# A change to a kernel

A Trainium2 kernel in raw Bass. Each change is traced through the code before it is run; then its result is given, and at the end why.

## The inputs

From the reference program:

~~~python
D_MODEL = 2048
BATCH = 1
SEQ = 256
DEPTH = 1
D_MIX = D_MODEL
D_LRU = D_MIX // 2
D_RET = D_MIX - D_LRU
LRU_BLOCKS = 8
LRU_BLOCK_W = D_LRU // LRU_BLOCKS
CONV_W = 4
LRU_C = 8.0
RET_HEADS = 8
RET_HD = D_RET // RET_HEADS
CHUNK = 128
ROPE_BASE = 10000.0
D_FF = ((8 * D_MODEL + 3 * 256 - 1) // (3 * 256)) * 256
EPS = 1e-6
SPLITS = (D_LRU, 2 * D_LRU, 2 * D_LRU + D_RET, 2 * D_LRU + 2 * D_RET, 2 * D_LRU + 3 * D_RET)
D_IN = 2 * D_LRU + 4 * D_RET
GRID_W = 64
CTX_LEN = 256
D_SGU = D_MODEL // 4
SGU_HEADS = 4
SGU_HD = D_SGU // SGU_HEADS
SGU_CHUNK = 128
D_MLSTM = D_MODEL // 2
MLSTM_HEADS = 4
MLSTM_HD = D_MLSTM // MLSTM_HEADS
MLSTM_CHUNK = 128
QK_CONV = 3
D_POOL = D_MODEL // 4
POOL_WINDOWS = (2, 4, 8, 16)
POOL_GC = D_POOL // len(POOL_WINDOWS)
N_GATES = 2 * 2 * MLSTM_HEADS
OFF_U = 0
OFF_V = OFF_U + D_SGU
OFF_P = OFF_V + D_SGU
OFF_Q = OFF_P + D_POOL
OFF_O = OFF_Q + D_MLSTM
OFF_K = OFF_O + D_MLSTM
OFF_VM = OFF_K + D_MLSTM
OFF_G = OFF_VM + D_MLSTM
def setup_inputs(seed=0):
    out = dict(first_inputs(seed))
    for name, value in second_inputs(seed + 1).items():
        if name != "x":
            out[name + "_2"] = value
    return out
def setup_inputs(seed=0):
    import zlib
    import numpy as np
    out = dict(_drawn_inputs(seed))
    spreads = {}
    factors = {'ln1_w': 2.794,
     'conv_b': 3.105,
     'gate_a_b': 64.0,
     'gate_x_b': 55.733,
     'ret_gn_w': 6.287,
     'ln2_w': 3.99,
     'final_norm_w': 2.784,
     'ctx_2': 4.078,
     'c_ctx_2': 4.571,
     'ada_b_2': 2.953,
     'norm_mix_2': 4.089,
     'norm_ffn_2': 18.908,
     'sgu_norm_2': 8.0,
     'sgu_b_2': 4.675,
     'mlstm_norm_2': 42.419,
     'pool_scale_2': 3.384,
     'qk_conv_2': 3.285}
    for name, (base, spread) in spreads.items():
        noise = np.random.default_rng([zlib.crc32(name.encode()), seed]).standard_normal(out[name].shape)
        drawn = base * np.exp(spread * noise) if base else spread * noise
        out[name] = __import__('jax').numpy.asarray(drawn.astype(out[name].dtype))
    for name, factor in factors.items():
        out[name] = (out[name] * factor).astype(out[name].dtype)
    return out
~~~

## The kernel

This version passes the check below. Parts that the changes do not touch are left out, as marked.

~~~python
from contextlib import ExitStack
import numpy as np
import concourse.bass as bass
from concourse import mybir
ALU = mybir.AluOpType
ACT = mybir.ActivationFunctionType
AX = mybir.AxisListType
F32 = mybir.dt.float32
F32R = mybir.dt.float32r
U32 = mybir.dt.uint32
I32 = mybir.dt.int32
P = 128
NB = 2
T = NB * P
D = 2048
KT = D // P
EPS = 1e-6
CW = 512
CK = 4
CPT = KT // CK
SLOTS_W = 4
LEAD = 2
D_LRU = 1024
LB = D_LRU // P
CONV_W = 4
LRU_C = 8.0
HEADS = 8
W_IN_TILES = 6144 // CW
D_FF = 5632
FT = D_FF // CW
C_Q, C_V, C_G = 2048, 4096, 5120
D_SGU = 512
SH = 4
PW = (2, 4, 8, 16)
GRID_W = 64
MH = 4
MD = 256
MKT = MD // P
D_ML = MH * MD
MB = D_ML // P
O_U, O_V, O_P, O_Q, O_O, O_K, O_VM, O_G = 0, 512, 1024, 1536, 2560, 3584, 4608, 5632
W2_TILES = O_G // CW
CTX_TILES = 2 * D_ML // CW
NG = 16
VA = MD + 1
NKEY = 128
PH = 8
TOPK = 16
SLOTS = PH * TOPK
GATH = 8
GSTEP = 2 * GATH
LOWEST = -3.0e38
ADA_TILES = 6 * D // CW
ADA_STEP = 2
OUT_TILES = D // CW
FF_FIRST = "gggg" + "uauauaua" + "aaaa"
FF_STEP = "gggg" + "uauauaua" + "dadadaad"
FF_LAST = "aad" * 4
S_IN = 0
S_OUT = S_IN + W_IN_TILES * CPT
S_FFN = S_OUT + OUT_TILES * CPT
S_STEP = S_FFN + len(FF_FIRST)
S_LAST = S_STEP + (FT - 1) * len(FF_STEP)
S_CTX = S_LAST + len(FF_LAST)
S_IN2 = S_CTX + CTX_TILES * CPT
S_OUT2 = S_IN2 + W2_TILES * CPT
S_WQ = S_OUT2 + OUT_TILES * CPT
NCH = S_WQ + OUT_TILES * CPT
Q_IN = 0
Q_OUT = Q_IN + W_IN_TILES
Q_FFN = Q_OUT + OUT_TILES
Q_CTX = Q_FFN + 2 * FT
Q_IN2 = Q_CTX + CTX_TILES
Q_OUT2 = Q_IN2 + W2_TILES
Q_WQ = Q_OUT2 + OUT_TILES
COL, NCOL = {}, 0
# ... lines 77 to 84 left out
def lin(const, i=None, step=0):
    return const if i is None else i * step + const
def build(nc, a, out, until=99):
    with ExitStack() as ctx:
        sems = {}
        def sem(name):
            if name not in sems:
                sems[name] = ctx.enter_context(nc.semaphore(name))
            return sems[name]
        class Chain:
            def __init__(self, eng, name):
                self.eng, self.sem, self.n = eng, sem(name), 0
            def mark(self, ins):
                self.n += 1
                ins.then_inc(self.sem, 1)
            def sync(self):
                self.eng.wait_ge(self.sem, self.n)
            def __call__(self, ins):
                self.mark(ins)
                self.sync()
# ... lines 105 to 110 left out
        arena = ctx.enter_context(nc.sbuf_tensor("arena", [P, words], F32))
        arena_at = nc.lookup_mloc(arena).addr
        def view(name, where, off, shape, dt=F32):
            return nc.alloc_sbuf_tensor_at(name, [P] + shape, dt, offset=arena_at + 4 * (region[where] + off))
# ... lines 115 to 117 left out
        X = view("X", "X", 0, [NB, D])
        UH = view("UH", "UH", 0, [KT, T], F32R)
        UL = view("UL", "UL", 0, [KT, T], F32R)
        raw = view("raw", "RAW", 0, [SLOTS_W, CK * CW])
        WH = view("WH", "WH", 0, [SLOTS_W, CK * CW], F32R)
        WL = view("WL", "RAW", 0, [SLOTS_W, CK * CW], F32R)
        bank = [ctx.enter_context(nc.psum_tensor(f"bank{i}", [P, CW], F32)) for i in range(8)]
        ACC = [bank[0:2], bank[2:4]]
        DB = bank[4:8]
        ALLB = DB + bank[0:4]
        small_at = [0]
        def tiny(name, shape, dt=F32):
            n = int(np.prod(shape))
            v = view(name, "small", small_at[0], shape, dt)
            small_at[0] += -(-n // 8) * 8
            assert small_at[0] <= 512
            return v
        def col(name, j=0, n=1, rows=P):
            o, w = COL[name]
            assert j + n <= w
            return cols[0:rows, o + j:o + j + n]
# ... lines 139 to 153 left out
        XN = view("XN", "TMP", 0, [NB, D])
# ... lines 155 to 169 left out
        FH = view("FH", "P", 0, [CK, T], F32R)
        FL = view("FL", "P", 1024, [CK, T], F32R)
# ... lines 172 to 176 left out
        def half(j):
            return lambda b: Pin[:, b // 4, 1024 * j + (b % 4) * T:1024 * j + (b % 4 + 1) * T]
        def wide(j):
            return Pin[:, :, 1024 * j:1024 * (j + 1)]
# ... lines 181 to 195 left out
        P2 = view("P2", "P", 0, [NB, O_G])
        XN2 = view("XN2", "P", 0, [NB, D])
        l_pad = view("l_pad", "TMP", 4112, [MB, T + 2])
        l_v1 = view("l_v1", "TMP", 4112, [NB, MH, VA])
# ... lines 200 to 211 left out
        q_tok = view("q_tok", "P", 8192, [NB, D])
        q_t = view("q_t", "P", 4096, [2 * PH, T])
        key_s = view("key_s", "P", 8192, [NB, 2 * PH, NKEY])
        cand = view("cand", "TMP", 0, [PH, TOPK, TOPK])
        hot = view("hot", "TMP", 4096, [PH, TOPK, TOPK])
        top_v = view("top_v", "MISC", 0, [2 * PH, TOPK])
        top_i = view("top_i", "MISC", 256, [2 * PH, TOPK], U32)
        top_f = view("top_f", "MISC", 512, [2 * PH, TOPK])
        best_v = view("best_v", "MISC", 768, [PH, TOPK])
        best_i = view("best_i", "MISC", 896, [PH, TOPK], U32)
        pick_i = view("pick_i", "P", 4096, [SLOTS], U32)
        pick_f = view("pick_f", "P", 4096 + SLOTS, [SLOTS])
        exp_f = [view(f"exp_f{i}", "P", 4096 + SLOTS * (2 + i), [SLOTS]) for i in range(2)]
        soft = view("soft", "P", 4096 + SLOTS * 4, [PH])
        idx = view("idx", "P", 4096 + SLOTS * 5, [NB, SLOTS], U32)
        gate_w = view("gate_w", "P", 4096 + SLOTS * 7, [NB, SLOTS])
        dots = view("dots", "P", 4096 + SLOTS * 9, [NB, SLOTS])
        step_dots = view("step_dots", "P", 4096 + SLOTS * 11, [GSTEP])
        step_idx = view("step_idx", "P", 4096 + SLOTS * 12, [2, GATH], U32)
        v_sum = view("v_sum", "P", 8192, [2, D])
        nfin = view("nfin", "TMP", 0, [D])
        rows_g = view("rows_g", "RAW", 0, [GATH, D])
        gtok = tiny("gtok", [NB, NG])
        m_st = tiny("m_st", [2, 2 * NB + 1])
# ... lines 236 to 240 left out
        def lat_half(o):
            return lambda b: P2[:, b // 4, o + (b % 4) * T:o + (b % 4 + 1) * T]
# ... lines 243 to 265 left out
        def span(n):
            return slice(n * P, (n + 1) * P)
        def scan_ap(x, d, n):
            r = x[:, d, n * P:(n + 1) * P]
            return r if d == 0 else r[:, ::-1]
        def last_of(x, d, n):
            t = (n + 1) * P - 1 if d == 0 else n * P
            return x[:, d, t:t + 1]
        def hdim(x):
            return x[:, :].unsqueeze(2)
        block = ctx.enter_context(nc.Block())
        @block.sync
        def _(sp):
            sp.dma_start(cols[:, 0:NCOL], a["cols"]).then_inc(sem("cols_landed"), 16)
            sp.dma_start(ident[:, :], a["ident"]).then_inc(sem("ident_landed"), 16)
            def load_chunk(c, s):
                sp.dma_start(raw[:, s, :], a["wstream"][c]).then_inc(raw_landed[s], 16)
            for s in range(SLOTS_W):
                load_chunk(s, s)
            loads = [S_OUT, S_OUT, S_FFN, S_CTX, S_IN2, S_IN2, S_OUT2, S_OUT2, NCH, NCH]
            with sp.Fori(1, min(loads[min(until, 9)] + SLOTS_W, NCH) // SLOTS_W) as i:
                for s in range(SLOTS_W):
                    sp.wait_ge(split_used, lin(s + 1 - SLOTS_W, i, SLOTS_W))
# ... lines 289 to 298 left out
        def _(pool):
# ... lines 300 to 320 left out
            if until < 9:
                return
            for table, g0, b in (("u_tab", 0, 0), ("u_tab", SLOTS, 1), ("v_tab", 2 * SLOTS, 0), ("v_tab", 3 * SLOTS, 1)):
                if g0 < 2 * SLOTS:
                    pool.wait_ge(sem("idx_ready"), b + 1)
                with pool.Fori(0, SLOTS // GSTEP) as i:
                    for s in range(GSTEP):
                        if s % GATH == 0:
                            pool.tensor_copy(step_idx[:, s // GATH, :], idx[:, b, bass.ds(lin(s, i, GSTEP), GATH)]).then_inc(
                                sem("step_idx_ready"), 1)
                            pool.wait_ge(sem("step_idx_ready"), lin(g0 // GATH + s // GATH + 1, i, GSTEP // GATH))
                        pool.wait_ge(sem("row_used"), lin(g0 + s + 1, i, GSTEP))
                        pool.sem_inc(sem("gathers"), 1)
                        pool.indirect_dma_start(
                            out=rows_g[:, s % GATH, :], out_offset=None, in_=a[table],
                            in_offset=bass.IndirectOffsetOnAxis(ap=step_idx[:, s // GATH, s % GATH:s % GATH + 1], axis=0),
                        ).then_inc(sem(f"row_landed{s % GATH}"), 16)
        @block.tensor
        def _(pe):
# ... lines 340 to 353 left out
            def tile(n, q, par, i=None, per=0, qper=0):
                pe.wait_ge(acc_free_act, lin(q + 1, i, qper))
                pe.wait_ge(acc_free_dve, lin(q + 1, i, qper))
                for m in range(CPT):
                    products(n + m, ACC[par], m * CK, CK, i, per, UH, UL, first=m == 0, last=m == CPT - 1)
            def linear(n0, q0, tiles):
                with pe.Fori(0, tiles // 2) as i:
                    for par in range(2):
                        tile(n0 + CPT * par, q0 + par, (q0 + par) % 2, i, 2 * CPT, 2)
                if tiles % 2:
                    tile(n0 + CPT * (tiles - 1), q0 + tiles - 1, (q0 + tiles - 1) % 2)
            def turn(src, banks, name, wait=None, per_bank=4):
                for j, bk in enumerate(banks):
                    if wait:
                        wait(j)
                    for m in range(per_bank):
                        mm = pe.transpose(bk[:, m * P:(m + 1) * P], src(j, m), ident[:, :])
                    mm.then_inc(sem(name), 1)
            def norm_turned(rows, call, xn):
                pe.wait_ge(sem("xn_ready"), NB * (rows + 1))
                turn(lambda j, m: xn[:, m % 2, (2 * j + m // 2) * P:(2 * j + m // 2 + 1) * P], ALLB, "xn_turned")
            def u_ready(call):
                pe.wait_ge(sem("u_ready"), KT * (call + 1))
# ... lines 377 to 464 left out
            def turn_ff(i=None, nth=0):
                pe.wait_ge(sem("ff_ready"), lin(nth + 1, i, 1))
                for j in range(2):
                    for m in range(4):
                        k = 2 * j + m // 2
                        mm = pe.transpose(bank[2 + j][:, m * P:(m + 1) * P], ff[:, m % 2, k * P:(k + 1) * P], ident[:, :])
                mm.then_inc(sem("ff_turned"), 1)
            def ada_turned(i=None, nth=0):
                for t in range(ADA_STEP):
                    pe.wait_ge(sem("ada_rows_ready"), lin(ADA_STEP * nth + t + 1, i, ADA_STEP))
                    for j in range(CW // P):
                        mm = pe.matmul(ACC[0][t][:, 2 * j:2 * j + 2], ada_rows[0:4, t, j * P:(j + 1) * P],
                                       col("sel", 0, 2, rows=4), start=True, stop=True)
                    mm.then_inc(sem("ada_cols"), 1)
# ... lines 479 to 481 left out
            ada_turned()
            with pe.Fori(0, FT - 1) as i:
                step(FF_STEP, S_STEP, i, tile=1)
                ada_turned(i, 1)
# ... lines 486 to 490 left out
            def gates(s):
                g = DB[2]
                for b in range(NB):
                    for k in range(KT):
                        for part in (UH, UL):
                            mm = pe.matmul(g[:, b * NG:(b + 1) * NG], part[:, k, span(b)].bitcast(F32), wg[:, k, :],
                                           start=part is UH and k == 0, stop=part is UL and k == KT - 1)
                mm.then_inc(sem("gate_ps"), 1)
            def gate_rows(s):
                pe.wait_ge(sem("gtok_ready"), s + 1)
                for typ in range(2):
                    for d in range(2):
                        for b in range(NB):
                            mm = pe.matmul(DB[2 + typ][0:MH, d * T + b * P:d * T + (b + 1) * P],
                                           gtok[:, b, (2 * d + typ) * MH:(2 * d + typ + 1) * MH], ident[:, :], start=True,
                                           stop=True)
                mm.then_inc(sem("gate_rows_ps"), 1)
            def keys_turned(S):
                turn(lambda j, m: S.k_raw(m % 2, 2 * j + m // 2), bank[0:4], "k_turned")
                pe.wait_ge(sem("k_silu"), S.s + 1)
                for j in range(4):
                    for m in range(4):
                        mm = pe.transpose(bank[j][:, m * P:(m + 1) * P], S.kT(4 * (j % 2) + m)[:, span(j // 2)], ident[:, :])
                    mm.then_inc(sem("k_back"), 1)
# ... lines 515 to 530 left out
            def update(S, n):
                for h in range(MH):
                    pe.wait_ge(sem("vw_ready"), upd[0] * MH + h + 1)
                    for kt in range(MKT):
                        mm = pe.matmul(ALLB[2 * h + kt][:, 0:VA], S.k_tok(n, h * MD + kt * P, P), vw[:, h % 2, :], start=True,
                                       stop=True)
                    mm.then_inc(sem("state_ps"), 1)
                upd[0] += 1
                pe.wait_ge(sem("state_ready"), upd[0])
# ... lines 540 to 556 left out
            if until < 6:
                return
            norm_turned(4, 3, XN2)
            u_ready(3)
            linear(S_IN2, Q_IN2, W2_TILES)
# ... lines 562 to 584 left out
            L = streams[1]
# ... lines 586 to 604 left out
                def weights(h):
                    pe.matmul(DB[h % 2][:, 0:P], ident[0:MH, h:h + 1].to_broadcast([MH, P]), L.b[:, d, span(n)], start=True,
                              stop=False)
                    pe.matmul(DB[h % 2][:, 0:P], ident[:, :], mask[:, d, :], start=False, stop=True).then_inc(
                        sem("arg_ps"), 1)
# ... lines 610 to 632 left out
            def spread(column):
                for j in range(4):
                    for m in range(4):
                        mm = pe.matmul(DB[j][:, m * P:(m + 1) * P], column(4 * j + m).to_broadcast([P, P]), ident[:, :],
                                       start=True, stop=True)
                    mm.then_inc(sem("spread_ps"), 1)
# ... lines 639 to 643 left out
            pe.wait_ge(sem("spread_ready"), 8)
            norm_turned(5, 4, XN2)
            u_ready(4)
            spread(lambda k: sc_ffn[:, k:k + 1])
# ... lines 648 to 656 left out
            for b in range(NB):
                for hp in range(2 * PH):
                    mm = pe.matmul(ALLB[4 * b + hp // 4][:, (hp % 4) * NKEY:(hp % 4 + 1) * NKEY], q_t[:, hp, span(b)],
                                   keys[:, hp % 2, :], start=True, stop=True)
                    if hp % 4 == 3:
                        mm.then_inc(sem("key_ps"), 1)
        @block.scalar
        def _(act):
            chain = Chain(act, "act_chain")
            def hi(n, i=None, per=0):
                if i is None and n >= NCH:
                    return
                act.wait_ge(raw_landed[n % SLOTS_W], lin(16 * (n // SLOTS_W + 1), i, 16 * per // SLOTS_W))
                act.activation(WH[:, n % SLOTS_W, :], raw[:, n % SLOTS_W, :], ACT.Copy).then_inc(hi_ready, 1)
            def tile(n, evacuate, i=None, per=0):
                for m in range(CPT):
                    hi(n + LEAD + m, i, per)
                act.wait_ge(split_used, lin(n + CPT, i, per))
                evacuate()
            def linear(n0, q0, tiles, evacuate):
                pairs = tiles // 2
                last = n0 + tiles * CPT == NCH
                with act.Fori(0, pairs - last) as i:
                    for par in range(2):
                        tile(n0 + CPT * par, lambda: evacuate((q0 + par) % 2, lin(par, i, 2)), i, 2 * CPT)
                for t in range(2 * (pairs - last), tiles):
                    tile(n0 + CPT * t, lambda: evacuate((q0 + t) % 2, t))
            def to(dst, width):
                def evacuate(par, t):
                    act.activation(dst(t), ACC[par][0][:, 0:width], ACT.Copy).then_inc(acc_free_act, 1)
                return evacuate
            def nothing(par, t):
                act.sem_inc(acc_free_act, 1)
            def root(call):
                act.wait_ge(sem("ms_ready"), call + 1)
                act.activation(rms[:, :], ms[:, :], ACT.Sqrt).then_inc(sem("rms_ready"), 1)
            def norm_turned(rows, call, scale, bias=None):
                root(rows)
                for j in range(8):
                    act.wait_ge(sem("xn_turned"), 8 * call + j + 1)
                    for m in range(2):
                        k = 2 * j + m
                        src = ALLB[j][:, m * T:(m + 1) * T]
                        if bias is None:
                            ins = act.activation(UH[:, k, :], src, ACT.Copy, scale=scale(k))
                        else:
                            ins = act.activation(UH[:, k, :], src, ACT.Identity, scale=scale(k), bias=bias(k))
                        ins.then_inc(sem("uh_ready"), 1)
# ... lines 705 to 713 left out
            norm_turned(0, 0, lambda k: col("ln1", k))
            linear(S_IN, Q_IN, W_IN_TILES, to(lambda t: Pin[:, 0, bass.ds(t * CW, CW)], CW))
            if until < 2:
                return
# ... lines 718 to 785 left out
            def turned(i=None, nth=0):
                act.wait_ge(sem("ff_turned"), lin(nth + 1, i, 1))
                for k in range(CK):
                    act.activation(FH[:, k, :], bank[2 + k // 2][:, (k % 2) * T:(k % 2 + 1) * T], ACT.Copy).then_inc(
                        sem("ffh_ready"), 1)
            step(FF_FIRST, S_FFN)
            turned()
            with act.Fori(0, FT - 1) as i:
                step(FF_STEP, S_STEP, i, tile=1)
                turned(i, 1)
# ... lines 796 to 799 left out
            def pads(name, base, banks, pad, done):
                for j in range(4):
                    act.wait_ge(sem(name), base + j + 1)
                    act.activation(pad[:, 2 * j:2 * j + 2, 1:T + 1], banks[j][:, :].rearrange("p (b t) -> p b t", t=T),
                                   ACT.Copy).then_inc(sem(done), 1)
# ... lines 805 to 835 left out
            norm_turned(3, 2, lambda k: sc_mix[:, 1, k:k + 1], lambda k: modt[:, k, 1:2])
            linear(S_CTX, Q_CTX, CTX_TILES, to(lambda t: kv[:, 0, bass.ds(t * CW, CW)], CW))
            if until < 5:
                return
# ... lines 840 to 843 left out
            norm_turned(4, 3, lambda k: sc_mix[:, 0, k:k + 1], lambda k: modt[:, k, 0:1])
            linear(S_IN2, Q_IN2, W2_TILES, to(lambda t: P2[:, 0, bass.ds(t * CW, CW)], CW))
            if until < 7:
                return
# ... lines 848 to 863 left out
            L = streams[1]
# ... lines 865 to 876 left out
                def weights(h):
                    act.wait_ge(sem("arg_ps"), x + h + 1)
                    if x + h >= 2:
                        act.wait_ge(sem("num_ps"), x + h - 1)
                    act.activation(wb[:, h % 2, :], DB[h % 2][:, 0:P], ACT.Exp, bias=co[:, 0, d, n, h:h + 1]).then_inc(
                        sem("w_exp"), 1)
# ... lines 883 to 903 left out
            def spread(q, dst):
                for j in range(4):
                    act.wait_ge(sem("spread_ps"), 4 * q + j + 1)
                    act.activation(dst[:, j * CW:(j + 1) * CW], DB[j][:, :], ACT.Copy).then_inc(sem("spread_ready"), 1)
# ... lines 908 to 913 left out
            spread(3, sh_row)
            linear(S_WQ, Q_WQ, OUT_TILES, to(lambda t: q_tok[:, 0, bass.ds(t * CW, CW)], CW))
            act.wait_ge(sem("hf_ready"), NB)
            for j in range(8):
# ... lines 918 to 920 left out
            for j in range(8):
                act.wait_ge(sem("key_ps"), j + 1)
                act.activation(key_s[:, j // 4, 4 * (j % 4):4 * (j % 4) + 4, :],
                               ALLB[j][:, :].rearrange("p (b t) -> p b t", t=NKEY), ACT.Copy).then_inc(sem("key_s_ready"), 1)
            if until < 9:
                return
# ... lines 927 to 929 left out
            act.wait_ge(sem("dots_done"), 1)
            act.activation(dots[:, :, :], dots[:, :, :], ACT.Gelu_apprx_tanh).then_inc(sem("dots_gelu"), 1)
            act.dma_start(nfin[:, :], a["nfin"].partition_broadcast(P)).then_inc(sem("nfin_landed"), 16)
            for b in range(NB):
# ... lines 934 to 936 left out
        def _(dve):
            link = Chain(dve, "dve_chain")
            def lo(n, i=None, per=0):
                if i is None and n >= NCH:
                    return
                dve.wait_ge(hi_ready, lin(n + 1, i, per))
                dve.tensor_tensor(WL[:, n % SLOTS_W, :], raw[:, n % SLOTS_W, :], WH[:, n % SLOTS_W, :].bitcast(F32),
                                  ALU.subtract).then_inc(lo_ready, 1)
            def tile(n, evacuate, i=None, per=0):
                for m in range(CPT):
                    lo(n + LEAD + m, i, per)
                dve.wait_ge(split_used, lin(n + CPT, i, per))
                evacuate()
            def linear(n0, q0, tiles, evacuate):
                pairs = tiles // 2
                last = n0 + tiles * CPT == NCH
                with dve.Fori(0, pairs - last) as i:
                    for par in range(2):
                        tile(n0 + CPT * par, lambda: evacuate((q0 + par) % 2, lin(par, i, 2)), i, 2 * CPT)
                for t in range(2 * (pairs - last), tiles):
                    tile(n0 + CPT * t, lambda: evacuate((q0 + t) % 2, t))
            def to(dst, width):
                def evacuate(par, t):
                    dve.tensor_copy(dst(t), ACC[par][1][:, 0:width]).then_inc(acc_free_dve, 1)
                return evacuate
            def add_to_x(par, t):
                for b in range(NB):
                    x = X[:, b, bass.ds(t * CW, CW)]
                    ins = dve.tensor_tensor(x, ACC[par][b][:, :], x, ALU.add)
                ins.then_inc(acc_free_dve, 1)
            def norm_rows(call, x, xn):
                for b in range(NB):
                    link(dve.tensor_tensor_reduce(xn[:, b, :], x[:, b, :], x[:, b, :], 1.0, 0.0, ALU.mult, ALU.add,
                                                  ss[:, b:b + 1]))
                dve.tensor_scalar(ms[:, :], ss[:, :], 1.0 / D, EPS, ALU.mult, ALU.add).then_inc(sem("ms_ready"), 1)
                dve.wait_ge(sem("rms_ready"), call + 1)
                link(dve.reciprocal(rinv[:, :], rms[:, :]))
                for b in range(NB):
                    dve.tensor_scalar(xn[:, b, :], x[:, b, :], rinv[:, b:b + 1], None, ALU.mult).then_inc(
                        sem("xn_ready"), 1)
            def norm_turned(rows, call, x, xn, scale, bias=None):
                norm_rows(rows, x, xn)
                for k in range(KT):
                    src = ALLB[k // 2][:, (k % 2) * T:(k % 2 + 1) * T]
                    dve.wait_ge(sem("uh_ready"), KT * call + k // 2 * 2 + 2)
                    if bias is None:
                        ins = dve.scalar_tensor_tensor(UL[:, k, :], src, scale(k), UH[:, k, :].bitcast(F32), ALU.mult,
                                                       ALU.subtract)
                    else:
                        link(dve.tensor_scalar(mod_tmp[:, k % 2, :], src, scale(k), bias(k), ALU.mult, ALU.add))
                        ins = dve.tensor_tensor(UL[:, k, :], mod_tmp[:, k % 2, :], UH[:, k, :].bitcast(F32), ALU.subtract)
                    ins.then_inc(sem("u_ready"), 1)
# ... lines 989 to 1011 left out
            norm_turned(0, 0, X, XN, lambda k: col("ln1", k))
            linear(S_IN, Q_IN, W_IN_TILES, to(lambda t: Pin[:, 1, bass.ds(t * CW, CW)], CW))
            if until < 2:
                return
# ... lines 1016 to 1113 left out
            def up(i=None, nth=0):
                dve.wait_ge(acc_free_act, lin(Q_FFN + 2 + 2 * (nth + 1), i, 2))
                if i is not None:
                    dve.wait_ge(sem("ff_turned"), lin(nth, i, 1))
                for b in range(NB):
                    ins = dve.tensor_tensor(ff[:, b, :], ACC[1][b][:, :], ff_g[:, b, :], ALU.mult)
                ins.then_inc(sem("ff_ready"), 1)
                dve.sem_inc(acc_free_dve, 2)
            def turned(i=None, nth=0):
                for k in range(CK):
                    dve.wait_ge(sem("ffh_ready"), lin(CK * nth + k // 2 * 2 + 2, i, CK))
                    dve.tensor_tensor(FL[:, k, :], bank[2 + k // 2][:, (k % 2) * T:(k % 2 + 1) * T],
                                      FH[:, k, :].bitcast(F32), ALU.subtract).then_inc(sem("ffT_ready"), 1)
            def add_down(n, j, i=None, per=0):
                dve.wait_ge(split_used, lin(n + 1, i, per))
                for b in range(NB):
                    x = X[:, b, j * CW:(j + 1) * CW]
                    ins = dve.tensor_tensor(x, DB[2 * (j % 2) + b][:, :], x, ALU.add)
                ins.then_inc(sem("down_added"), 1)
            def step(kinds, n, i=None, tile=0):
                m = dict.fromkeys(kinds, 0)
                for p, kind in enumerate(kinds):
                    lo(n + LEAD + p, i, len(FF_STEP))
                    m[kind] += 1
                    if kind == "u" and m[kind] == CPT:
                        dve.wait_ge(split_used, lin(n + p + 1, i, len(FF_STEP)))
                        up(i, tile)
                    if kind == "d":
                        add_down(n + p, m[kind] - 1, i, len(FF_STEP))
            def modulation(i=None, nth=0):
                for t in range(ADA_STEP):
                    dve.wait_ge(sem("ada_cols"), lin(ADA_STEP * nth + t + 1, i, ADA_STEP))
                    w = CW // P
                    m = modt[:, bass.ds(lin(w * (ADA_STEP * nth + t), i, w * ADA_STEP), w), :]
                    dve.tensor_tensor(m, ACC[0][t][:, 0:2 * w].rearrange("p (j r) -> p j r", r=2), m, ALU.add).then_inc(
                        sem("mod_ready"), 1)
            step(FF_FIRST, S_FFN)
            turned()
            modulation()
            with dve.Fori(0, FT - 1) as i:
                step(FF_STEP, S_STEP, i, tile=1)
                modulation(i, 1)
# ... lines 1156 to 1174 left out
            def conv(S, dst, taps, padded, base):
                for j in range(4):
                    dve.wait_ge(sem(padded), base + (4 if S.lat else j + 1))
                    for tap in range(3):
                        for b in (2 * j, 2 * j + 1):
                            w, x = col("qkconv", tap * 2 * MB + taps + b), S.pad[:, b, tap:tap + T]
                            if tap == 0:
                                link.mark(dve.tensor_scalar(dst(b), x, w, None, ALU.mult))
                            else:
                                link.mark(dve.scalar_tensor_tensor(dst(b), x, w, dst(b), ALU.mult, ALU.add))
                        link.sync()
            def edges(S):
                for t in (0, T + 1):
                    link.mark(dve.memset(S.pad[:, :, t:t + 1], 0.0))
                link.sync()
            def gates(s):
                dve.wait_ge(sem("gate_ps"), s + 1)
                dve.tensor_copy(gtok[:, :, :], DB[2][:, 0:NB * NG].rearrange("p (b g) -> p b g", g=NG)).then_inc(
                    sem("gtok_ready"), 1)
# ... lines 1194 to 1225 left out
            def columns(S):
                dve.wait_ge(sem("cols_ps"), S.s + 1)
                for k in range(5) if S.lat else (1, 4):
                    w = 2 * NB * MH
                    link.mark(dve.tensor_copy(co[:, k, :, :, :].rearrange("p d n h -> p (d n h)"), DB[2][:, k * w:(k + 1) * w]))
                link.sync()
                dve.sem_inc(sem("co_ready"), 1)
            def ones(S):
                link.mark(dve.memset(S.v1[:, :, :, MD:VA], 1.0))
                for n in range(NB):
                    link.mark(dve.tensor_copy(S.v1[:, n, :, 0:MD], S.v(n).rearrange("p (h e) -> p h e", e=MD)))
                link.sync()
# ... lines 1238 to 1255 left out
            norm_turned(3, 2, ctx_x, ctx_n, lambda k: sc_mix[:, 1, k:k + 1], lambda k: modt[:, k, 1:2])
            linear(S_CTX, Q_CTX, CTX_TILES, to(lambda t: kv[:, 1, bass.ds(t * CW, CW)], CW))
            if until < 5:
                return
            C = streams[0]
# ... lines 1261 to 1275 left out
            if until < 6:
                return
            norm_turned(4, 3, X, XN2, lambda k: sc_mix[:, 0, k:k + 1], lambda k: modt[:, k, 0:1])
            linear(S_IN2, Q_IN2, W2_TILES, to(lambda t: P2[:, 1, bass.ds(t * CW, CW)], CW))
            gates(1)
            if until < 7:
# ... lines 1282 to 1308 left out
            L = streams[1]
            dve.wait_ge(sem("pool_y_ps"), len(PW))
            edges(L)
            qT = lat_half(O_Q)
            conv(L, qT, 0, "q_pad_ready", 0)
            dve.sem_inc(sem("q_conv"), 1)
            conv(L, L.kT, MB, "k_pad_ready", 4)
            dve.sem_inc(sem("k_conv"), 1)
            dve.wait_ge(acc_free_act, Q_OUT2 + 2)
            dve.wait_ge(acc_free_dve, Q_OUT2 + 2)
            ones(L)
            dve.sem_inc(sem("v1_ready"), 1)
            gate_rows(L)
            dve.wait_ge(sem("ml_scores"), 1)
            for j in range(2):
                link.mark(dve.tensor_copy(sc_t[:, 2 * j:2 * j + 2, :, :].rearrange("p h n t -> p (h n t)"), DB[j][:, :]))
            link.sync()
            dve.sem_inc(sem("sc_t_ready"), 1)
            columns(L)
            x = 0
            for step, d, n in L.steps:
                def weights(h):
                    dve.wait_ge(sem("w_exp"), x + h + 1)
                    dve.tensor_tensor(wb[:, h % 2, :], wb[:, h % 2, :], sc_t[:, h, n, :], ALU.mult).then_inc(sem("w_ready"), 1)
                weights(0)
                for h in range(MH):
                    if h + 1 < MH:
                        weights(h + 1)
                    dve.wait_ge(sem("inter_ready"), x + h + 1)
                    t = ml_t[:, h % 2, :]
                    link(dve.tensor_tensor(t, t, ACC[h % 2][0][:, 0:VA], ALU.add))
                    link(dve.scalar_tensor_tensor(den[:, 0:1], t[:, MD:VA], -1.0, t[:, MD:VA], ALU.mult, ALU.max))
                    link(dve.tensor_scalar(den[:, 0:1], den[:, 0:1], co[:, 3, d, n, h:h + 1], None, ALU.max))
                    link(dve.reciprocal(den[:, 1:2], den[:, 0:1]))
                    y = P2[:, n, O_K + h * MD:O_K + (h + 1) * MD]
                    if step == 0:
                        ins = dve.tensor_scalar(y, t[:, 0:MD], den[:, 1:2], None, ALU.mult)
                    else:
                        ins = dve.scalar_tensor_tensor(y, t[:, 0:MD], den[:, 1:2], y, ALU.mult, ALU.add)
                    ins.then_inc(sem("h_ready"), 1)
                x += MH
                dve.wait_ge(sem("h_ready"), x)
                if step == 0:
                    update(L, d, n)
            nh = [P, MH, MD]
            for n in range(NB):
                y = P2[:, n, O_K:O_K + D_ML]
                sq = P2[:, n, O_Q:O_Q + D_ML]
                link(dve.tensor_tensor(sq, y, y, ALU.mult))
                link(dve.tensor_reduce(l_ms[2][:, n * MH:(n + 1) * MH], sq.rearrange("p (h e) -> p h e", e=MD), AX.X, ALU.add))
            dve.tensor_scalar(l_ms[0][:, :], l_ms[2][:, :], 1.0 / MD, EPS, ALU.mult, ALU.add).then_inc(sem("ml_ms"), 1)
            dve.wait_ge(sem("ml_root"), 1)
            link(dve.reciprocal(l_ms[2][:, :], l_ms[1][:, :]))
            dve.wait_ge(sem("ml_gate"), 1)
            for n in range(NB):
                y = P2[:, n, O_K:O_K + D_ML]
                yh = y.rearrange("p (h e) -> p h e", e=MD)
                link(dve.tensor_tensor(yh, yh, l_ms[2][:, n * MH:(n + 1) * MH].unsqueeze(2).to_broadcast(nh), ALU.mult))
                link(dve.tensor_tensor(y, y, P2[:, n, O_O:O_O + D_ML], ALU.mult))
            dve.sem_inc(sem("ml_y_ready"), 1)
            for b in range(MB):
                dve.wait_ge(sem("yh2_ready"), 8 + b // 2 * 2 + 2)
                dve.scalar_tensor_tensor(UL[:, 4 + b, :], DB[b // 2][:, (b % 2) * T:(b % 2 + 1) * T], col("mlnorm", b),
                                         UH[:, 4 + b, :].bitcast(F32), ALU.mult, ALU.subtract).then_inc(sem("y2_ready"), 1)
            if until < 8:
                return
            def add_gated(par, t):
                for b in range(NB):
                    ins = dve.tensor_tensor(g_tmp[:, b, :], ACC[par][b][:, :], gb1[:, bass.ds(t * CW, CW)], ALU.mult)
                ins.then_inc(sem("gated"), 1)
                dve.wait_ge(sem("gated"), t + 1)
                for b in range(NB):
                    x = X[:, b, bass.ds(t * CW, CW)]
                    ins = dve.tensor_tensor(x, g_tmp[:, b, :], x, ALU.add)
                ins.then_inc(acc_free_dve, 1)
            dve.wait_ge(sem("spread_ready"), 8)
            linear(S_OUT2, Q_OUT2, OUT_TILES, add_gated)
            dve.wait_ge(acc_free_dve, Q_WQ + 2)
            norm_turned(5, 4, X, XN2, lambda k: sc_ffn[:, k:k + 1], lambda k: modt[:, 3 * KT + k, 0:1])
            linear(S_WQ, Q_WQ, OUT_TILES, to(lambda t: q_tok[:, 1, bass.ds(t * CW, CW)], CW))
            dve.wait_ge(sem("spread_ready"), 16)
            for b in range(NB):
                link(dve.tensor_tensor(XN2[:, b, :], XN2[:, b, :], sc_row[:, :], ALU.mult))
                link(dve.tensor_tensor(XN2[:, b, :], XN2[:, b, :], sh_row[:, :], ALU.add))
                dve.sem_inc(sem("hf_ready"), 1)
            if until < 9:
                return
            def top16(values, keep, pos):
                for r in range(2):
                    w = slice(8 * r, 8 * r + 8)
                    for v, k in zip(values, keep):
                        link.mark(dve.max(k[:, w], v))
                    link.sync()
                    for v, k, p in zip(values, keep, pos):
                        link.mark(dve.max_index(p[:, w], k[:, w], v))
                        if r == 0:
                            link.mark(dve.match_replace(v, k[:, w], v, LOWEST))
                    link.sync()
            def choose(b):
                dve.wait_ge(sem("key_s_ready"), 8)
                top16([key_s[:, b, hp, :] for hp in range(2 * PH)], [top_v[:, hp, :] for hp in range(2 * PH)],
                      [top_i[:, hp, :] for hp in range(2 * PH)])
                link.mark(dve.tensor_copy(top_f[:, :, :], top_i[:, :, :]))
                both = top_v[:, :, :].rearrange("p (h s) k -> p h s k", s=2)
                full = [P, PH, TOPK, TOPK]
                link(dve.tensor_tensor(cand[:, :, :, :], both[:, :, 0, :].unsqueeze(3).to_broadcast(full),
                                       both[:, :, 1, :].unsqueeze(2).to_broadcast(full), ALU.add))
                top16([cand[:, h, :, :].rearrange("p a b -> p (a b)") for h in range(PH)], [best_v[:, h, :] for h in range(PH)],
                      [best_i[:, h, :] for h in range(PH)])
                ranks = best_i[:, :, :].rearrange("p h k -> p (h k)")
                of = top_f[:, :, :].rearrange("p (h s) k -> p h s k", s=2)
                hots = hot[:, :, :, :].rearrange("p h j k -> p (h j) k")
                o = COL["iota"][0]
                for s in range(2):
                    op, by = (ALU.logical_shift_right, 4) if s == 0 else (ALU.bitwise_and, TOPK - 1)
                    link(dve.tensor_scalar(pick_i[:, :], ranks, by, None, op))
                    link(dve.tensor_copy(pick_f[:, :], pick_i[:, :]))
                    link(dve.tensor_tensor(hots, cols[:, o:o + TOPK].unsqueeze(1).to_broadcast([P, SLOTS, TOPK]),
                                           pick_f[:, :].unsqueeze(2).to_broadcast([P, SLOTS, TOPK]), ALU.is_equal))
                    link(dve.tensor_tensor(hot[:, :, :, :], hot[:, :, :, :], of[:, :, s, :].unsqueeze(2).to_broadcast(full),
                                           ALU.mult))
                    link(dve.tensor_reduce(exp_f[s][:, :], hots, AX.X, ALU.add))
                link(dve.scalar_tensor_tensor(pick_f[:, :], exp_f[0][:, :], float(NKEY), exp_f[1][:, :], ALU.mult, ALU.add))
                dve.tensor_copy(idx[:, b, :], pick_f[:, :]).then_inc(sem("idx_ready"), 1)
                w = gate_w[:, b, :].rearrange("p (h k) -> p h k", k=TOPK)
                dve.tensor_tensor(w, best_v[:, :, :], best_v[:, :, 0:1].to_broadcast([P, PH, TOPK]), ALU.subtract).then_inc(
                    sem("best_ready"), 1)
                dve.wait_ge(sem("soft_exp"), b + 1)
                link(dve.tensor_reduce(soft[:, :], w, AX.X, ALU.add))
                link(dve.reciprocal(soft[:, :], soft[:, :]))
                link(dve.tensor_tensor(w, w, soft[:, :].unsqueeze(2).to_broadcast([P, PH, TOPK]), ALU.mult))
            def landed(g0, s, i):
                dve.wait_ge(sem(f"row_landed{s % GATH}"), lin(16 * ((g0 + s) // GATH + 1), i, 16 * GSTEP // GATH))
            dve.sem_inc(sem("row_used"), GATH)
            for b in range(NB):
                choose(b)
            for b in range(NB):
                g0 = b * SLOTS
                with dve.Fori(0, SLOTS // GSTEP) as i:
                    for s in range(GSTEP):
                        landed(g0, s, i)
                        r = rows_g[:, s % GATH, :]
                        dve.tensor_tensor_reduce(r, r, XN2[:, b, :], 1.0, 0.0, ALU.mult, ALU.add,
                                                 step_dots[:, s:s + 1]).then_inc(sem("row_used"), 1)
                    dve.wait_ge(sem("row_used"), lin(GATH + g0 + GSTEP, i, GSTEP))
                    dve.tensor_copy(dots[:, b, bass.ds(i * GSTEP, GSTEP)], step_dots[:, :]).then_inc(sem("dots_kept"), 1)
                    dve.wait_ge(sem("dots_kept"), lin(b * SLOTS // GSTEP + 1, i, 1))
            dve.wait_ge(sem("dots_kept"), NB * SLOTS // GSTEP)
            dve.sem_inc(sem("dots_done"), 1)
            dve.wait_ge(sem("dots_gelu"), 1)
            link(dve.tensor_tensor(gate_w[:, :, :], gate_w[:, :, :], dots[:, :, :], ALU.mult))
            for b in range(NB):
                g0 = (NB + b) * SLOTS
                link(dve.memset(v_sum[:, :, :], 0.0))
                with dve.Fori(0, SLOTS // GSTEP) as i:
                    for s in range(GSTEP):
                        landed(g0, s, i)
                        dve.wait_ge(sem("row_used"), lin(GATH + g0 + s - 1, i, GSTEP))
                        v = v_sum[:, s % 2, :]
                        dve.scalar_tensor_tensor(v, rows_g[:, s % GATH, :], gate_w[:, b, bass.ds(lin(s, i, GSTEP), 1)], v,
                                                 ALU.mult, ALU.add).then_inc(sem("row_used"), 1)
                dve.wait_ge(sem("row_used"), GATH + g0 + SLOTS)
                v = v_sum[:, 0, :]
                link(dve.tensor_tensor(v, v, v_sum[:, 1, :], ALU.add))
                link(dve.tensor_tensor(v, v, gb2[:, :], ALU.mult))
                x = X[:, b, :]
                link(dve.tensor_tensor(x, x, v, ALU.add))
                link(dve.tensor_tensor_reduce(v_sum[:, 1, :], x, x, 1.0, 0.0, ALU.mult, ALU.add, ss[:, b:b + 1]))
                dve.tensor_scalar(ms[:, b:b + 1], ss[:, b:b + 1], 1.0 / D, EPS, ALU.mult, ALU.add).then_inc(sem("fin_ms"), 1)
                dve.wait_ge(sem("fin_root"), b + 1)
                link(dve.reciprocal(rinv[:, b:b + 1], rms[:, b:b + 1]))
                dve.wait_ge(sem("nfin_landed"), 16)
                dve.scalar_tensor_tensor(x, x, rinv[:, b:b + 1], nfin[:, :], ALU.mult, ALU.mult).then_inc(
                    sem("out_ready"), 1)
def tables():
    f = np.float32
    pos, half = np.arange(T, dtype=f), P // 2
    freq = (f(10000.0) ** (-np.arange(0, P, 2, dtype=f) / f(P))).astype(f)
    ang = pos[:, None] * freq[None, :]
    rope = np.stack([np.cos(ang), np.sin(ang)], 1).astype(f).reshape(NB, P, 2, half).transpose(1, 0, 2, 3)
    lg = np.log1p(-np.exp2(-5.0 - np.arange(HEADS, dtype=np.float64)))
    k = np.arange(P)
    diff = k[None, :] - k[:, None]
    decay = np.where(diff[:, None, :] >= 0, np.exp(lg[None, :, None] * np.maximum(diff, 0)[:, None, :]), 0.0) * P ** -0.5
    xi = np.exp(lg[None, :] * (k[:, None] + 1))
    zeta = np.exp(lg[None, :] * (P - 1 - k[:, None])) * P ** -0.5
    rows = T // GRID_W
    pool = np.zeros((P, len(PW), NB, T))
    for g, w in enumerate(PW):
        def box(n):
            i = np.arange(n)
            lo, hi = np.clip(i - w // 2, 0, n), np.clip(i - w // 2 + w, 0, n)
            return ((i[None, :] >= lo[:, None]) & (i[None, :] < hi[:, None])).astype(np.float64)
        m = np.kron(box(rows), box(GRID_W))
        m = m / m.sum(1, keepdims=True) - np.eye(T)
        pool[:, g] = m.T.reshape(NB, P, T).transpose(1, 0, 2)
    mask = np.stack([np.where(diff >= 0, 0.0, -1e30), np.where(diff <= 0, 0.0, -1e30)], 1)
    sel = np.zeros((P, 2))
    sel[[0, 2], 0] = sel[[1, 3], 1] = 1.0
    out = {"rope": rope, "decay": decay, "pool_t": pool, "mask": mask, "ident": np.eye(P), "xi": xi, "zeta": zeta, "sel": sel,
           "iota": np.tile(np.arange(TOPK), (P, 1))}
    return {n: np.ascontiguousarray(v, dtype=f) for n, v in out.items()}
def chunks(w, rows_first=False):
    k, n = w.shape
    c = w.reshape(k // (CK * P), CK, P, n // CW, CW)
    c = c.transpose(0, 3, 2, 1, 4) if rows_first else c.transpose(3, 0, 2, 1, 4)
    return c.reshape(c.shape[0], c.shape[1], P, CK * CW)
def layout(v):
    t = tables()
    one = {n: np.asarray(x) for n, x in v.items()}
    first = {n: x[0] for n, x in one.items() if n not in ("x", "final_norm_w", "c_ctx_2", "ctx_2", "c_2", "norm_final_2")}
    stream = np.empty((NCH, P, CK * CW), np.float32)
    def put(at, c):
        c = c.reshape(-1, P, CK * CW)
        stream[at:at + len(c)] = c
    w2 = first["w_in_2"]
    put(S_IN, chunks(first["w_in"]))
    put(S_OUT, chunks(first["w_out"]))
    gate, up, down = chunks(first["w_ffn_gate"]), chunks(first["w_ffn_up"]), chunks(first["w_ffn_down"], True)
    ada = chunks(first["ada_w_2"])
    at = S_FFN
    for i in range(FT + 1):
        rest = {"g": list(gate[i]), "u": list(up[i])} if i < FT else {}
        rest["a"] = list(ada[ADA_STEP * i:ADA_STEP * (i + 1)].reshape(-1, P, CK * CW))
        rest["d"] = list(down[i - 1]) if i else []
        for kind in FF_FIRST if i == 0 else FF_STEP if i < FT else FF_LAST:
            stream[at] = rest[kind].pop(0)
            at += 1
    put(S_CTX, chunks(w2[:, O_K:O_G]))
    put(S_IN2, chunks(w2[:, :O_G]))
    put(S_OUT2, chunks(first["w_out_2"]))
    put(S_WQ, chunks(first["peer_wq_2"]))
    def down_cols(x):
        return np.ascontiguousarray(x.reshape(-1, P).T)
    parts = {"ln1": down_cols(first["ln1_w"]), "ln2": down_cols(first["ln2_w"]), "ba": down_cols(first["gate_a_b"]),
             "bx": down_cols(first["gate_x_b"]), "conv": down_cols(first["conv_w"]), "convb": down_cols(first["conv_b"]),
             "lam": down_cols(first["lru_lambda"]), "gnw": down_cols(first["ret_gn_w"]), "nmix": down_cols(first["norm_mix_2"]),
             "nffn": down_cols(first["norm_ffn_2"]), "ada_b": down_cols(first["ada_b_2"]),
# ... lines 1547 to 1555 left out
    def c(x):
        return np.ascontiguousarray(x)
# ... lines 1558 to 1567 left out
def kernel(**inputs):
    import concourse.bacc as bacc
    from concourse.bass_utils import run_bass_kernel_spmd
    nc = bacc.Bacc("TRN2", target_bir_lowering=False, num_devices=1)
    arrays = {f"in_{n}_dram": np.ascontiguousarray(x) for n, x in layout(inputs).items()}
    args = {n[3:-5]: nc.dram_tensor(n, x.shape, mybir.dt.from_np(x.dtype), kind="ExternalInput").ap()
            for n, x in arrays.items()}
    out = nc.dram_tensor("out_dram", (1, T, D), F32, kind="ExternalOutput").ap()
    build(nc, args, out)
    return run_bass_kernel_spmd(nc, [arrays], core_ids=[0]).results[0]["out_dram"]
~~~

## The check

Each version is built for the chip and then run in the instruction-level simulator with its race detector on. The run must end, and the outputs must be finite and agree with the reference within bounds. A version can fail by a data race, a semaphore race, a deadlock, NaN or inf, wrong values, a read of memory that it has not written, or a refusal by the build. The simulator fills memory that was never written with NaN and refuses most reads of bytes that still belong to an earlier tile.

## Change 1, to the kernel above

~~~diff
--- before.py
+++ after.py
@@ -1399,22 +1399,27 @@
                     for v, k in zip(values, keep):
                         link.mark(dve.max(k[:, w], v))
                     link.sync()
+                    yield
                     for v, k, p in zip(values, keep, pos):
                         link.mark(dve.max_index(p[:, w], k[:, w], v))
-                        if r == 0:
+                    if r == 0:
+                        yield
+                        for v, k in zip(values, keep):
                             link.mark(dve.match_replace(v, k[:, w], v, LOWEST))
                     link.sync()
+                    yield
             def choose(b):
-                dve.wait_ge(sem("key_s_ready"), 8)
-                top16([key_s[:, b, hp, :] for hp in range(2 * PH)], [top_v[:, hp, :] for hp in range(2 * PH)],
+                dve.wait_ge(sem("key_s_ready"), 4 * (b + 1))
+                yield from top16([key_s[:, b, hp, :] for hp in range(2 * PH)], [top_v[:, hp, :] for hp in range(2 * PH)],
                       [top_i[:, hp, :] for hp in range(2 * PH)])
                 link.mark(dve.tensor_copy(top_f[:, :, :], top_i[:, :, :]))
                 both = top_v[:, :, :].rearrange("p (h s) k -> p h s k", s=2)
                 full = [P, PH, TOPK, TOPK]
                 link(dve.tensor_tensor(cand[:, :, :, :], both[:, :, 0, :].unsqueeze(3).to_broadcast(full),
                                        both[:, :, 1, :].unsqueeze(2).to_broadcast(full), ALU.add))
-                top16([cand[:, h, :, :].rearrange("p a b -> p (a b)") for h in range(PH)], [best_v[:, h, :] for h in range(PH)],
+                yield from top16([cand[:, h, :, :].rearrange("p a b -> p (a b)") for h in range(PH)], [best_v[:, h, :] for h in range(PH)],
                       [best_i[:, h, :] for h in range(PH)])
+                dve.wait_ge(sem("key_s_ready"), 8)
                 ranks = best_i[:, :, :].rearrange("p h k -> p (h k)")
                 of = top_f[:, :, :].rearrange("p (h s) k -> p h s k", s=2)
                 hots = hot[:, :, :, :].rearrange("p h j k -> p (h j) k")
@@ -1428,6 +1433,7 @@
                     link(dve.tensor_tensor(hot[:, :, :, :], hot[:, :, :, :], of[:, :, s, :].unsqueeze(2).to_broadcast(full),
                                            ALU.mult))
                     link(dve.tensor_reduce(exp_f[s][:, :], hots, AX.X, ALU.add))
+                    yield
                 link(dve.scalar_tensor_tensor(pick_f[:, :], exp_f[0][:, :], float(NKEY), exp_f[1][:, :], ALU.mult, ALU.add))
                 dve.tensor_copy(idx[:, b, :], pick_f[:, :]).then_inc(sem("idx_ready"), 1)
                 w = gate_w[:, b, :].rearrange("p (h k) -> p h k", k=TOPK)
@@ -1437,23 +1443,31 @@
                 link(dve.tensor_reduce(soft[:, :], w, AX.X, ALU.add))
                 link(dve.reciprocal(soft[:, :], soft[:, :]))
                 link(dve.tensor_tensor(w, w, soft[:, :].unsqueeze(2).to_broadcast([P, PH, TOPK]), ALU.mult))
-            def landed(g0, s, i):
+            def landed(g0, s, i=None):
                 dve.wait_ge(sem(f"row_landed{s % GATH}"), lin(16 * ((g0 + s) // GATH + 1), i, 16 * GSTEP // GATH))
             dve.sem_inc(sem("row_used"), GATH)
-            for b in range(NB):
-                choose(b)
-            for b in range(NB):
-                g0 = b * SLOTS
-                with dve.Fori(0, SLOTS // GSTEP) as i:
-                    for s in range(GSTEP):
-                        landed(g0, s, i)
-                        r = rows_g[:, s % GATH, :]
-                        dve.tensor_tensor_reduce(r, r, XN2[:, b, :], 1.0, 0.0, ALU.mult, ALU.add,
-                                                 step_dots[:, s:s + 1]).then_inc(sem("row_used"), 1)
-                    dve.wait_ge(sem("row_used"), lin(GATH + g0 + GSTEP, i, GSTEP))
-                    dve.tensor_copy(dots[:, b, bass.ds(i * GSTEP, GSTEP)], step_dots[:, :]).then_inc(sem("dots_kept"), 1)
-                    dve.wait_ge(sem("dots_kept"), lin(b * SLOTS // GSTEP + 1, i, 1))
-            dve.wait_ge(sem("dots_kept"), NB * SLOTS // GSTEP)
+            for _ in choose(0):
+                pass
+            pieces = choose(1)
+            for s in range(SLOTS):
+                landed(0, s)
+                r = rows_g[:, s % GATH, :]
+                dve.tensor_tensor_reduce(r, r, XN2[:, 0, :], 1.0, 0.0, ALU.mult, ALU.add, dots[:, 0, s:s + 1]).then_inc(
+                    sem("row_used"), 1)
+                if s % GATH == GATH - 1:
+                    next(pieces, None)
+            for _ in pieces:
+                pass
+            with dve.Fori(0, SLOTS // GSTEP) as i:
+                for s in range(GSTEP):
+                    landed(SLOTS, s, i)
+                    r = rows_g[:, s % GATH, :]
+                    dve.tensor_tensor_reduce(r, r, XN2[:, 1, :], 1.0, 0.0, ALU.mult, ALU.add,
+                                             step_dots[:, s:s + 1]).then_inc(sem("row_used"), 1)
+                dve.wait_ge(sem("row_used"), lin(GATH + SLOTS + GSTEP, i, GSTEP))
+                dve.tensor_copy(dots[:, 1, bass.ds(i * GSTEP, GSTEP)], step_dots[:, :]).then_inc(sem("dots_kept"), 1)
+                dve.wait_ge(sem("dots_kept"), lin(1, i, 1))
+            dve.wait_ge(sem("dots_kept"), SLOTS // GSTEP)
             dve.sem_inc(sem("dots_done"), 1)
             dve.wait_ge(sem("dots_gelu"), 1)
             link(dve.tensor_tensor(gate_w[:, :, :], gate_w[:, :, :], dots[:, :, :], ALU.mult))
~~~

### Trace

1. The hunks in order.
 - `top16`: becomes a generator with yields. In round 0 all `max_index` now come first, then a yield, then all `match_replace`. Touches key_s/cand, top_v/top_i, best_v/best_i and `dve_chain`.
 - `choose` entry: the `key_s_ready` wait goes from 8 to `4 * (b + 1)`. Both `top16` calls become `yield from`, and a wait for 8 is added before `ranks`.
 - `choose` s loop: a yield after each `exp_f[s]` reduce.
 - `landed`: `i` becomes optional.
 - Driver: `choose(0)` is exhausted, then 128 unrolled dot products for b=0 write `dots[:, 0, s:s+1]` directly, with one `next(pieces, None)` every 8. The rest of `choose(1)` follows, then the Fori for b=1 through `step_dots`. `dots_kept` now counts 1 to 8.

2. Round order in `top16`. Before, each `match_replace(v)` directly followed its own `max_index(v)`. For round 0 with 16 values, the new stream is 16 `max` marked, sync, 16 `max_index` marked, yield, 16 `match_replace` marked, sync. Does `max_index` still search unreplaced values? Yes: every index search is issued before any replacement. Searches and replacements both read `k[:, w]`, completed by the sync after `max`. Does the round 1 `max` read completed replacements? `link.sync()` after the replacements waits for `self.n`, which includes them. The write over `v` follows a read of `v` on one engine. There is no value flowing from `max_index` to `match_replace`, so the same-engine read-after-write warning does not apply; the write over `v` has no wait after the read, as in the version before, which passes the check. Round 1 writes w = 8:16, a different slice from round 0. Closed.

3. Chain counts across yields. `Chain.n` is a Python count, so each interleaved piece must be emitted exactly once per marked instruction. `for s in range(SLOTS)` is a Python loop and the drain `for _ in pieces` is also Python; no piece sits inside `dve.Fori`. The dot products increment `row_used`, not `dve_chain`. Counts and increments stay equal.

4. How far does `choose(1)` get? Yields per `top16`: round 0 has three, round 1 has two, so 5. Two calls give 10, the s loop gives 2, total 12. `next` is called at s = 7, 15, ..., 127, 16 times. The 13th call, at s = 103, runs the tail and ends the generator; calls 14 to 16 return None. The drain emits nothing. All of `choose(1)` is emitted once.

5. The earlier `key_s_ready` wait. ACT's loop writes `key_s[:, j // 4, ...]` after `key_ps`, then increments. Value 4 means j = 0..3 complete, which is all of `key_s[:, 0]`. `choose(0)` reads and replaces only `key_s[:, 0, hp, :]`, P words 8192 to 10239. ACT may still write b=1 at 10240 to 12287. Disjoint. For `choose(1)` the threshold is 8.

6. What can be overwritten between 4 and 8? PE may still be reading `q_t[:, hp, span(1)]` and `keys`. `q_t` covers P 4096 to 8191. The buffers there that are still to be written are pick_i, pick_f, exp_f, soft, idx, gate_w, dots, step_dots and step_idx. The first write to any of them in `choose(0)` is `pick_i`, after the added `wait_ge(key_s_ready, 8)`. Eight increments require ACT to have seen `key_ps` 8, so the last key matmul is done. That closes `q_t`.
 Before that wait, writes go to `key_s[:, 0]`, MISC 0 to 1023 (top_v, top_i, top_f, best_v, best_i) and TMP 0 to 2047 (cand, 8×16×16 words). Is `keys` in one of those ranges? Its view is in left-out lines, so the overlap cannot be formed. This stays an open risk. `hot` is written after the wait for 8.
 PSUM is untouched by VectorE here, so PE's b=1 writes meet no new access to a bank.

7. First dot products, b=0. The pool starts gathers after `idx_ready` 1. Its `row_used` wait for gather g is g+1, and DVE's initial increment is 8, so gathers 0..7 go out free. s=0: DVE waits `row_landed0` ≥ 16 and `row_used` becomes 9, which releases gather 8 into slot 0. s=64: waits `16 * 9` = 144. s=127: waits `row_landed7` ≥ 256. One slot has at most one gather in flight, since the next needs the slot's use, so 16 is always a full landing. `lin(x, None)` returns x.

8. Could the pool and DVE block each other? At s=127 the pool needs `idx_ready` 2 for gather 128. The DVE loop for b=0 needs only gathers 0..127, and their indices come from `idx[:, 0]`. `idx_ready` 2 is issued in the tail at s=103. The tail waits `soft_exp` 2, fed by ACT lines left out. ACT's part hangs on `best_ready`, which DVE increments just before that wait. The printed ACT tail waits for `dots_done` only afterwards. No cycle is shown.

9. Interleaved memory. The dots write rows_g slots and `dots[:, 0, s]` at P 5248+s and read `XN2[:, 0]` at P 0 to 2047. `choose(1)` writes key_s (10240 up), MISC, cand, hot and P 4096 to 4735 (pick through soft), `idx[:, 1]` at 4864 to 4991, and `gate_w[:, 1]` at 5120 to 5247. The dots range 5248 to 5375 starts just after. No overlap. Pool reads `idx[:, 0]`, 4736 to 4863, while DVE writes `idx[:, 1]`. Gathers into rows_g already ran beside `choose(1)` under the old order, since `idx_ready` 1 released them. XN2's last writes were linked before `hf_ready`.

10. Reused temporaries between the two chooses. `choose(0)` tail ends with a linked multiply. `choose(1)` overwrites top_v and best_v afterwards; the last `best_v` reader carries `best_ready`, and `soft_exp` 1 follows it. `pick_f`'s reader, the `idx` copy, is earlier still in the FIFO.

11. Removed `step_dots` staging for b=0. The deleted lines copied to dots and waited `dots_kept`. Who guarantees `dots[:, 0]` before ACT's Gelu? The b=1 loop waits `row_used` ≥ 8+128+16 = 152 in trip 0 and 264 in trip 7. All increments of that semaphore come from DVE: 8, then 128, then 16 per trip. 264 is reachable only when every reduce is complete, the 128 unrolled ones included. Then `dots_done` is issued. Ordered.

12. The b=1 loop. `dots_kept` waits: trip 0 waits 1, trip 3 waits 4, trip 7 waits 8; the final wait is `128 // 16` = 8. `step_dots` is overwritten in the next trip only after the copy completes. `row_landed` for s=0, trip 0: 16×17 = 272, consistent with 16 earlier landings. The v_tab loops still start from `row_used` 8+256 and are unchanged.

13. Operands. `dots[:, 0, s:s+1]` is a static [P,1] fp32 SBUF accumulator output, the same form as the old `step_dots` column. `v_sum` overlays key_s at P 8192, but its memset comes after all of `choose(1)` and the `dots_gelu` wait. Closed.

14. Weighing. No certain fault appears. The riskiest new access is the early part of `choose(0)` beside PE's b=1 key matmuls. The added wait for 8 closes it over q_t, and only the unprinted place of `keys` remains, which could give a data race. The forecast is that the version passes.

Verdict before the run: it passes the check (chance of passing: 86 in 100).

### Result

The version passed the check.

## Why change 1 passed

A near version failed with a data race:

~~~text
RaceCondition: Single-core race (core 0)
WRITE(pick_f_148) without proper synchronization with prior op READ(q_t_138) which is PE instruction #8721, but this WRITE is only synchronized with PE instructions through #8720.
Prior Instruction I-4287 :  PE Matmult out=[dt.float32@bank0_set:[[512, 128], [1, 128]]] in=[dt.float32@keys_105_set:[[256, 128], [1, 128]], dt.float32@q_t_138_set+128:[[4096, 128], [1, 128]]] start_tensor_calc=True stop_tensor_calc=True tile_size=(128, 128) tile_position=(0, 0) 
[cut]
~~~

From that version to this one:

~~~diff
--- before.py
+++ after.py
@@ -1420,4 +1420,5 @@
                 yield from top16([cand[:, h, :, :].rearrange("p a b -> p (a b)") for h in range(PH)], [best_v[:, h, :] for h in range(PH)],
                       [best_i[:, h, :] for h in range(PH)])
+                dve.wait_ge(sem("key_s_ready"), 8)
                 ranks = best_i[:, :, :].rearrange("p h k -> p (h k)")
                 of = top_f[:, :, :].rearrange("p (h s) k -> p h s k", s=2)
~~~

The easiest break is the weakened entry wait. `dve.wait_ge(sem("key_s_ready"), 4 * (b + 1))` lets `choose(0)` start once `key_s[:, 0]` is evacuated, while TensorE may still run the b=1 key matmuls. Those read `q_t[:, hp, span(1)]`, and `q_t` fills P words 4096 to 8191, the region where `pick_i`, `pick_f` and the other selection buffers lie. Before those writes only MISC 0 to 1023, TMP 0 to 2047 and `key_s[:, 0]` are written.

The added `dve.wait_ge(sem("key_s_ready"), 8)` stands before them. The eighth increment comes from a ScalarE copy that waited for `key_ps` 8, after the last key matmul.

The near version lacks only that line. Its message names `pick_f_148` against a read of `q_t_138_set+128` by PE instruction #8721, ordered only through #8720. `pick_f` occupies words 4224 to 4351, exactly `q_t[:, 0, 128:256]`, and the output in bank0 is `ALLB[4]`, so the reader is the first b=1 matmul. `pick_i`, at 4096 to 4223, meets only the b=0 half of `q_t`, whose matmuls value 4 already covers. The old entry wait of 8 protected all of this. The overlap comes from the code, and the missing order from the message.

The trace in hindsight. The forecast was right. Step 6 decided it: it found `q_t` under the selection buffers and the added wait for 8 that orders them.

Step 9 is false in one number: "P 4096 to 4735 (pick through soft)". `soft` starts at 4608 and holds 8 words, so those buffers end at 4615. Its conclusion stands.

Step 6 left the place of `keys` open; the pass shows the detector found no conflict there in this program. Step 8 rested on left-out ScalarE lines for `soft_exp`; the run ended, so those waits were met in the simulator. Behaviour on a chip was not run.

To carry over. When a wait's threshold is lowered so that one half of the work starts early, list every buffer written from there on that overlays an operand of the other half's producer, and find the full-count wait before the first such write.
